# Transformer stack with recurrence, mixture of experts, sparse and cross attention

A Trainium2 kernel in raw Bass, and a series of changes to it. Each change is traced through the code, then its result is given.

The kernel runs a stack of attention, linear recurrence, mixture-of-experts, cross-attention, feed-forward and convolution layers on 256 tokens, with weights streamed through a ring of 12 slots. In the expert section, each pass serves up to 64 tokens of one expert: the vector engine builds selection matrices, the tensor engine gathers tokens and runs the gate and up matmuls into `PS[4]` and `PS[5]` and the down matmuls into `PS[7]`. The scalar engine copies `PS[7]` to `yT`, the tensor engine transposes it back into `PS[4]` and `PS[5]`, the scalar and vector engines copy these to `ytok`, and scatter matmuls add the result to `PS[0]` to `PS[3]`. A runtime branch picks two experts per loop trip, or one expert in four token blocks. The engines run separate instruction streams, ordered only by counting semaphores; most waits in the expert section use the pass number n.

## The inputs

The reference program's inputs, by name, type and shape:

~~~text
x: float32 [1, 256, 1024]
norm1_g: float32 [1, 1024]
w_in: float32 [1, 1024, 1792]
q_norm_g: float32 [1, 64]
k_norm_g: float32 [1, 64]
conv_w: float32 [1, 4, 512]
conv_b: float32 [1, 512]
lru_wa: float32 [1, 2, 8, 64, 64]
lru_ba: float32 [1, 2, 512]
lru_wi: float32 [1, 2, 8, 64, 64]
lru_bi: float32 [1, 2, 512]
lru_lam: float32 [1, 2, 512]
attn_out_g: float32 [1, 512]
lru_out_g: float32 [1, 512]
w_out: float32 [1, 1024, 1024]
norm2_g: float32 [1, 1024]
w_router: float32 [1, 1024, 32]
b_router: float32 [1, 32]
w_gate: float32 [1, 32, 1024, 1024]
b_gate: float32 [1, 32, 1024]
w_up: float32 [1, 32, 1024, 1024]
b_up: float32 [1, 32, 1024]
w_down: float32 [1, 32, 1024, 1024]
b_down: float32 [1, 32, 1024]
final_g: float32 [1024]
mem_2: float32 [1, 256, 1024]
norm_mix_2: float32 [2, 1024]
norm_cross_2: float32 [2, 1024]
norm_mem_2: float32 [2, 1024]
norm_ffn_2: float32 [2, 1024]
w_in_ab_2: float32 [1, 1024, 3152]
a_q_norm_2: float32 [1, 128]
a_k_norm_2: float32 [1, 128]
pool_w_2: float32 [1, 4, 128, 128]
pool_scale_2: float32 [1, 512]
w_out_ab_2: float32 [1, 1024, 1024]
conv_w_in_2: float32 [1, 1024, 2048]
conv_b_in_2: float32 [1, 2048]
conv_dw_w_2: float32 [1, 31, 1024]
conv_dw_b_2: float32 [1, 1024]
conv_ln_g_2: float32 [1, 1024]
conv_ln_b_2: float32 [1, 1024]
conv_w_out_2: float32 [1, 1024, 1024]
cross_wq_2: float32 [2, 1024, 1024]
cross_wk_2: float32 [2, 1024, 1024]
cross_wv_2: float32 [2, 1024, 1024]
cross_q_norm_2: float32 [2, 256]
cross_k_norm_2: float32 [2, 256]
cross_wo_2: float32 [2, 1024, 1024]
ffn_w_gate_2: float32 [2, 1024, 2816]
ffn_w_up_2: float32 [2, 1024, 2816]
ffn_w_down_2: float32 [2, 2816, 1024]
~~~

## The kernel

This version passes the check below. Parts that the changes do not touch are left out, as marked.

~~~python
from contextlib import ExitStack
import numpy as np
import concourse.bass as bass
from concourse import mybir
F32 = mybir.dt.float32
I32 = mybir.dt.int32
ALU = mybir.AluOpType
ACT = mybir.ActivationFunctionType
AX = mybir.AxisListType.X
P = 128
T = 256
D = 1024
C = D // P
UNIT = 2048
RING = 12
E = 32
SLOT = 64
BLOCKS = T // SLOT
FF2 = 2816
NG = FF2 // 256
TAPS = 31
ROUNDS = 64 // 8
FAR = -3.0e38
TAKEN = -3.4e38
PLAN = [("lru_x", 2), ("q", 2), ("kv", 1), ("lru_gate", 2), ("lru_w", 1), ("w_out", 4), ("moe", 12 * E),
# ... lines 26 to 29 left out
AT = {}
N_UNITS = 0
# ... lines 32 to 35 left out
VECS = [("norm1", 8), ("norm2", 8), ("final", 8), ("mix0", 8), ("mix1", 8), ("cross0", 8), ("cross1", 8),
# ... lines 37 to 40 left out
VAT = {}
NV = 0
# ... lines 43 to 45 left out
TABLES = [("cos1", T), ("sin1", T), ("cos2", T), ("sin2", T), ("cos3", T), ("sin3", T), ("rot1", P),
          ("rot2", P), ("rot3", P), ("ident", P), ("ones", P), ("heads", P), ("before", P), ("iota", T),
          ("far", 2 * T), ("rcount", 64)]
TAT = {}
NT = 0
# ... lines 51 to 53 left out
RES = {1: 0, 4: 1, 5: 2, 6: 3, 7: 4, 8: 5}
def ffn_gate_unit(g):
    return 3 * g - 1 if g else 0
class Chain:
    def __init__(self, eng, sem, offset=0):
        self.eng, self.sem, self.offset, self.n = eng, sem, offset, 0
    def mark(self, ins):
        ins.then_inc(self.sem, 1)
        self.n += 1
    def settle(self):
        self.eng.wait_ge(self.sem, self.offset + self.n)
    def link(self, ins):
        self.mark(ins)
        self.settle()
def build(nc, x, mem, stream, vecs, tables, moe_b, b_down, w_router, b_router, out):
    with ExitStack() as ctx:
        def sb(name, shape, dt=F32):
            return ctx.enter_context(nc.sbuf_tensor(name, shape, dt))
        def sem(name):
            return ctx.enter_context(nc.semaphore(name))
# ... lines 74 to 77 left out
        B = sb("B", [P, 12560])
# ... lines 79 to 95 left out
        PS = [ctx.enter_context(nc.psum_tensor(f"bank{i}", [P, 512], F32)) for i in range(8)]
        def V(name, i=0, n=1):
            return vec[:, VAT[name] + i:VAT[name] + i + n]
        def tb(name):
            return tab[:, TAT[name]:TAT[name] + dict(TABLES)[name]]
        def reg(a, *shape, rows=P):
            n = int(np.prod(shape))
            v = B[0:rows, a:a + n]
            if len(shape) == 2:
                return v.rearrange("p (a b) -> p a b", a=shape[0])
            if len(shape) == 3:
                return v.rearrange("p (a b c) -> p a b c", a=shape[0], b=shape[1])
            return v
        def two(bank):
            return PS[bank][:, :].rearrange("p (a t) -> p a t", a=2)
        def over(ap, n):
            return ap.unsqueeze(1).broadcast_to((P, n, ap.shape[-1]))
        def along(ap, n):
            return ap.unsqueeze(2).broadcast_to((ap.shape[0], ap.shape[1], n))
# ... lines 115 to 135 left out
        G = reg(7680, 2, E + 1)
# ... lines 137 to 144 left out
        GT = reg(8192, T, rows=E)
# ... lines 146 to 172 left out
        NDIAG = 6
# ... lines 174 to 189 left out
        S = {n: sem(n) for n in names}
        moe_sem_names = """sel_ready selT_mm selT_ready xs_mm xs_ready early_a early_b early_d sig_in sig_ready
            h_ready y_ready tr_mm ylo_ready yhi_ready scat_mm chain""".split()
        M = {path: {n: sem(f"{path}_{n}") for n in moe_sem_names} for path in ("one", "all")}
        class Path:
            def __init__(self, name):
                self.name = name
                self.s = M[name]
                self.passes = 2 if name == "one" else BLOCKS
                self.iters = E // 2 if name == "one" else E
            def number(self, i, q):
                return i * self.passes + q
            def expert(self, i, q):
                return i * 2 + q if self.name == "one" else i
            def following(self, i, q):
                if self.name == "one":
                    return i * 2 + q + 1, 0
                return (i, q + 1) if q + 1 < BLOCKS else (i + 1, 0)
            def releases(self, q):
                return self.name == "one" or q == BLOCKS - 1
            def await_part(self, eng, i, q, part, units):
                if self.releases(q):
                    eng.wait_ge(S["units_done"], self.expert(i, q) * 12 + (AT["moe"] + units))
                else:
                    eng.wait_ge(self.s[f"early_{part}"], i * (BLOCKS - 1) + (q + 1))
        PATHS = (Path("one"), Path("all"))
# ... lines 216 to 256 left out
        def _(pe):
            def tile(u, t, n=P):
                return ring[:, u % RING, t * P:t * P + n]
            def await_unit(u):
                pe.wait_ge(landed[u % RING], 16 * (u // RING + 1))
# ... lines 262 to 270 left out
            def stat_pair(n, j):
                pe.wait_ge(S["sq_ready"], 4 * n + j + 1)
                for c in (2 * j, 2 * j + 1):
                    mm = pe.matmul(PS[4][:, 0:T], tb("ones"), sq[:, c, :], start=(c == 0), stop=(c == C - 1))
                if j == 3:
                    mm.then_inc(S["stat_mm"], 1)
            def output_linear(first, rhs, n, ready=None):
                for j in range(4):
                    stationary(first + j, two(j), rhs, ready if j == 0 else None)
                    if j and n is not None:
                        stat_pair(n, j - 1)
                if n is not None:
                    stat_pair(n, 3)
            def heads(first, count, score, output):
                def scores(a):
                    if a - first >= 2:
                        pe.wait_ge(S["exp_done"], a - 1)
                    score(a, two(2 + a % 2)).then_inc(S["score_mm"], 1)
# ... lines 289 to 342 left out
            for n in range(8):
                if n < 2:
                    pe.wait_ge(S["lgate_ready"], n + 1)
                else:
                    pe.wait_ge(S["lru_ev"], n - 1)
                for c in range(2):
                    mm = pe.matmul(two(n % 2)[:, c, :], tile(u, 2 * n + c), xc[:, 2 * (n % 2) + c, :],
                                   start=True, stop=True)
                mm.then_inc(S["lru_mm"] if n < 7 else S["units_done"], 1)
            def score1(a, bank):
                pe.wait_ge(S["qn_ready"], 3)
                for b in range(2):
                    mm = pe.matmul(bank[:, b, :], qg[:, a % 4, b * P:(b + 1) * P], kz[:, a // 4, :],
                                   start=True, stop=True)
                return mm
            def output1(a, bank):
                for kb in range(2):
                    mm = pe.matmul(bank[:, 0, :], vt1[:, kb, :], pT[:, a % 2, kb, :], start=(kb == 0),
                                   stop=(kb == 1))
                return mm
# ... lines 363 to 376 left out
                    mm = pe.matmul(PS[5][:, tk * E:(tk + 1) * E], xn[:, k, tk * P:(tk + 1) * P], wr[:, k, :],
                                   start=(k == 0), stop=(k == C - 1))
            mm.then_inc(S["rout_mm"], 1)
            for g in range(4):
                bank = PS[6 + g % 2]
                if g >= 2:
                    pe.wait_ge(S["tok_ready"], g - 1)
                for c in range(4):
                    mm = pe.transpose(bank[:, c * P:(c + 1) * P],
                                      xn[:, 4 * (g % 2) + c, (g // 2) * P:(g // 2 + 1) * P], tb("ident"))
                mm.then_inc(S["tok_mm"], 1)
            for c in range(C):
                mm = pe.matmul(PS[c // 2][:, (c % 2) * T:(c % 2 + 1) * T], tb("ident"), xT[:, c, :],
                               start=(c % 2 == 0), stop=False, skip_group_check=True)
            pe.wait_ge(S["mask_ready"], 1)
            cp = PS[5][:, 64:64 + 3 * E].rearrange("p (a e) -> p a e", a=3)
            pe.matmul(cp[:, 0, :], tb("before"), msk[:, 0, :], start=True, stop=True)
            for g, w in ((1, "before"), (2, "ones")):
                pe.matmul(cp[:, g, :], tb("ones"), msk[:, 0, :], start=True, stop=False)
                mm = pe.matmul(cp[:, g, :], tb(w), msk[:, 1, :], start=False, stop=True)
            mm.then_inc(S["cnt_mm"], 1)
            pe.wait_ge(S["lg_ready"], 3)
            for tk in range(2):
                mm = pe.transpose(PS[4][0:E, tk * P:(tk + 1) * P], G[:, tk, 0:E], tb("ident"))
            mm.then_inc(S["gt_mm"], 1)
            def select_T(path, n, s):
                pe.wait_ge(path.s["sel_ready"], n + 1)
                for tk in range(2):
                    mm = pe.matmul(PS[6][0:SLOT, tk * P:(tk + 1) * P], selg[s][:, tk, :], tb("ident"),
                                   start=True, stop=True)
                mm.then_inc(path.s["selT_mm"], 1)
            def gather(path, n, s):
                pe.wait_ge(path.s["selT_ready"], n + 1)
                for c in range(C):
                    for tk in range(2):
                        mm = pe.matmul(PS[6][:, c * SLOT:(c + 1) * SLOT], xtok[:, tk, c * P:(c + 1) * P],
                                       sel[s][:, tk, :], start=(tk == 0), stop=(tk == 1))
                mm.then_inc(path.s["xs_mm"], 1)
            def experts(path):
                pe.sem_inc(path.s["scat_mm"], 1)
                select_T(path, 0, 0)
                gather(path, 0, 0)
                with pe.Fori(0, path.iters) as i:
                    for q in range(path.passes):
                        n, s = path.number(i, q), q % 2
                        e = path.expert(i, q)
                        frees = path.releases(q)
                        pe.wait_ge(path.s["xs_ready"], n + 1)
                        for half in range(2):
                            pe.wait_ge(path.s["yhi_ready" if half else "ylo_ready"], n + 1)
                            for kind in range(2):
                                for pair in range(2):
                                    j = 4 * half + 2 * kind + pair
                                    pe.wait_ge(landed[j], e * 16 + 16 * (AT["moe"] // RING + 1))
                                    for m in range(2):
                                        at = (4 * kind + 2 * pair + m) * SLOT
                                        for k in range(C):
                                            mm = pe.matmul(PS[4 + half][:, at:at + SLOT], tile(j, m * C + k),
                                                           xs[s][:, k, :], start=(k == 0), stop=(k == C - 1))
                                    if frees:
                                        mm.then_inc(S["units_done"], 1)
                            if not frees:
                                mm.then_inc(path.s["early_b" if half else "early_a"], 1)
                            if half == 0:
                                select_T(path, n + 1, 1 - s)
                        gather(path, n + 1, 1 - s)
                        for d in range(4):
                            j = 8 + d
                            pe.wait_ge(landed[j], e * 16 + 16 * (AT["moe"] // RING + 1))
                            if d % 2 == 0:
                                pe.wait_ge(path.s["h_ready"], n * 2 + (d // 2 + 1))
                            if d == 0:
                                pe.wait_ge(path.s["y_ready"], n + 1)
                            for kk in range(2):
                                for m in range(C):
                                    mm = pe.matmul(PS[7][:, m * SLOT:(m + 1) * SLOT], tile(j, kk * C + m),
                                                   hT[:, 2 * d + kk, :], start=(d == kk == m == 0),
                                                   stop=(d == 3 and kk == 1), skip_group_check=True)
                            if frees:
                                mm.then_inc(S["units_done"], 1)
                        if not frees:
                            mm.then_inc(path.s["early_d"], 1)
                        pe.wait_ge(path.s["y_ready"], n + 2)
                        for m in range(C):
                            mm = pe.matmul(PS[4 + m // 4][0:SLOT, (m % 4) * P:(m % 4 + 1) * P], yT[:, m, :],
                                           tb("ident"), start=True, stop=True)
                        mm.then_inc(path.s["tr_mm"], 1)
                        pe.wait_ge(path.s["ylo_ready"], n + 2)
                        pe.wait_ge(path.s["yhi_ready"], n + 2)
                        for c in range(C):
                            mm = pe.matmul(PS[c // 2][:, (c % 2) * T:(c % 2 + 1) * T],
                                           ytok[:, c * P:(c + 1) * P], selgT[s][:, :], start=False, stop=False,
                                           skip_group_check=True)
                        mm.then_inc(path.s["scat_mm"], 1)
            pe.wait_ge(S["flag_ready"], 1)
            pe.wait_ge(S["tok_ready"], 4)
            pe.wait_ge(S["gt_ready"], 1)
            most = pe.value_load(flag[0:1, 0:1], min_val=0, max_val=T)
            with pe.If(most < SLOT + 1):
                experts(PATHS[0])
            with pe.Else():
                experts(PATHS[1])
            pe.wait_ge(S["bd_loaded"], 16)
            for c in range(C):
                mm = pe.matmul(PS[c // 2][:, (c % 2) * T:(c % 2 + 1) * T], bd[:, c * P:(c + 1) * P], GT[:, :],
                               start=False, stop=True, skip_group_check=True)
                if c % 2:
                    mm.then_inc(S["moe_mm"], 1)
            for n in (2, 3):
                for j in range(4):
                    stat_pair(n, j)
            for j in range(4):
                stationary(AT["iq"] + j, two(j), xn, (S["xn_ready"], 24) if j == 0 else None)
            u = AT["ikiw"]
            await_unit(u)
            for k in range(C):
                pe.matmul(PS[5][:, 0:T], tile(u, k), xn[:, k, :], start=(k == 0), stop=(k == C - 1))
            for b in range(2):
                for k in range(C):
                    mm = pe.matmul(PS[5][:, T + 16 * b:T + 16 * b + 16], xn[:, k, b * P:(b + 1) * P],
                                   ring[:, u % RING, C * P + 16 * k:C * P + 16 * k + 16],
                                   start=(k == 0), stop=(k == C - 1))
            mm.then_inc(S["units_done"], 1)
            for j in range(5):
                pe.wait_ge(S["iq_ready"], j + 1)
                if j >= 2:
                    pe.wait_ge(S["iqrot_read"], j - 1)
                if j < 4:
                    pe.matmul(two(6 + j % 2), tb("rot3"), iqr[:, 2 * j:2 * j + 2, :], start=True, stop=True)\
                        .then_inc(S["iqrot_mm"], 1)
                else:
                    pe.matmul(PS[6][:, 0:T], tb("rot3"), tv[:, 0, 0:T], start=True, stop=True)\
                        .then_inc(S["iqrot_mm"], 1)
            def index_scores(h):
                pe.wait_ge(S["iqn_ready"], 5)
                if h >= 2:
                    pe.wait_ge(S["relu_ready"], h - 1)
                for b in range(2):
                    mm = pe.matmul(two(h % 2)[:, b, :], iqr[:, h // 2, b * P:(b + 1) * P], iz[:, h % 2, :],
                                   start=True, stop=True)
                mm.then_inc(S["iscore_mm"], 1)
# ... lines 518 to 550 left out
            def score2(a, bank):
                pe.wait_ge(S["dqn_ready"], 4)
                h = a - 8
                for b in range(2):
                    mm = pe.matmul(bank[:, b, :], dqk[:, h, b * P:(b + 1) * P], dqk[:, 4 + h, :],
                                   start=True, stop=True)
                return mm
            def output2(a, bank):
                h = a - 8
                for kb in range(2):
                    mm = pe.matmul(bank[:, 0, :], dv[:, kb, h * P:(h + 1) * P], pT[:, a % 2, kb, :],
                                   start=(kb == 0), stop=(kb == 1))
                return mm
# ... lines 564 to 568 left out
            def cross(l):
# ... lines 570 to 577 left out
                for side, first, rhs, ready in ((0, ck, memn, (S["memn_ready"], 8 * l)),
                                                (1, cq, xn, (S["xn_ready"], 8 * (4 + 3 * l)))):
                    base = 8 * l + 4 * side
                    for j in range(4):
                        if j >= 2 or side:
                            pe.wait_ge(S["ck_raw"], base + j - 1 if j >= 2 else base)
                        stationary(first + j, two(2 + j % 2), rhs, ready if j == 0 else None)
                        if j:
                            head_sum(base + j - 1)
# ... lines 587 to 609 left out
                def output(a, bank):
                    h = (a - 12) % 4
                    for c in range(2):
                        for kb in range(2):
                            mm = pe.matmul(bank[:, c, :], cvt[:, kb, 256 * h + c * P:256 * h + (c + 1) * P],
                                           pT[:, a % 2, kb, :], start=(kb == 0), stop=(kb == 1))
                    return mm
# ... lines 617 to 620 left out
            def head_sum(p):
                pe.wait_ge(S["cksq_ready"], p + 1)
                if p:
                    pe.wait_ge(S["ckstd_ready"], p)
                for c in range(2):
                    mm = pe.matmul(PS[5][:, T:2 * T], tb("ones"), tsq[:, p % 2, c * T:(c + 1) * T],
                                   start=(c == 0), stop=(c == 1))
                mm.then_inc(S["ckstat_mm"], 1)
            def ffn(l):
                first, n = AT[f"ffn{l}"], 8 * (5 + 3 * l)
                at = [first]
                for g in range(NG):
                    for kind in range(2):
                        bank = 4 + 2 * (g % 2) + kind
                        if g >= 2:
                            pe.wait_ge(S["f_h"], NG * l + g - 1)
                        stationary(at[0], two(bank), xn, (S["xn_ready"], n) if g == kind == 0 else None)
                        at[0] += 1
                    if g:
# ... lines 640 to 657 left out
            for j in range(8):
                if j >= 4:
                    pe.wait_ge(S["hp_ready"], j - 3)
                stationary(AT["conv_in"] + j, two(j % 4), xn, (S["xn_ready"], 48) if j == 0 else None)
            for c in range(4):
                pe.wait_ge(S["hp_ready"], c + 1)
# ... lines 664 to 668 left out
            for c in range(C):
                if c < 4:
                    pe.wait_ge(S["hc_pe"], c + 1)
                else:
                    pe.wait_ge(S["hc_dve"], c - 3)
                mm = pe.matmul(PS[0][:, 0:T], tb("ones"), hc[:, c, :], start=(c == 0), stop=(c == C - 1))
# ... lines 675 to 685 left out
        def _(act):
            chain = Chain(act, S["act_chain"])
            def f(out_, in_, fn, **kw):
                return act.activation(out_, in_, fn, **kw)
            def squares(n, j, sem_=None, value=None, src=None):
# ... lines 691 to 694 left out
                elif n == 2:
                    act.wait_ge(S["xmoe_ready"], j + 1)
                else:
                    act.wait_ge(S["res_ready"], 4 * RES[n] + j + 1)
                f(sq[:, 2 * j:2 * j + 2, :], xT[:, 2 * j:2 * j + 2, :], ACT.Square).then_inc(S["sq_ready"], 1)
            def deviation(n, eps):
                act.wait_ge(S["stat_mm"], n + 1)
                f(std[:, 0:T], PS[4][:, 0:T], ACT.Sqrt, scale=1.0 / D, bias=V(eps)).then_inc(S["std_ready"], 1)
            def norm(n, eps="eps6"):
                for j in range(4):
                    squares(n, j)
                deviation(n, eps)
# ... lines 707 to 754 left out
            for n in range(8):
                d, kind, j = n // 4, (n // 2) % 2, n % 2
                if n < 7:
                    act.wait_ge(S["lru_mm"], n + 1)
                else:
                    act.wait_ge(S["units_done"], AT["lru_w"] + 1)
                for c in range(2):
                    ch = 2 * j + c
                    last = f((ii if kind else rr)[:, 4 * d + ch, :], two(n % 2)[:, c, :], ACT.Sigmoid,
                             bias=V("lru_b", 8 * kind + 4 * d + ch))
                last.then_inc(S["lru_ev"], 1)
# ... lines 766 to 768 left out
                f(th[:, n, :], rr[:, n, :], ACT.Tanh, scale=small[:, 24 + n:25 + n])
            chain.mark(f(gtmp[:, :, :], lgate[:, :, :], ACT.Square))
            chain.settle()
            for n in range(8):
                last = f(rr[:, n, :], rr[:, n, :], ACT.Exp, scale=small[:, 8 + n:9 + n])
            last.then_inc(S["lgsq_ready"], 1)
            act.wait_ge(S["m_ready"], 1)
            f(th[:, :, :], th[:, :, :], ACT.Sqrt).then_inc(S["mult_ready"], 1)
            act.wait_ge(S["ginner_ready"], 1)
            f(gtmp[:, :, :], gtmp[:, :, :], ACT.Sigmoid, scale=2.0 * float(np.sqrt(2.0 / np.pi)))\
                .then_inc(S["gsig_ready"], 1)
            heads(0, 8, 0.125, lambda a: two(2 + a % 2),
                  lambda a, bank: f(at1[64 * (a // 4):64 * (a // 4) + 64, a % 4, :],
                                    bank[64 * (a // 4):64 * (a // 4) + 64, 0, :], ACT.Copy))
            act.wait_ge(S["o_ready"], 8)
            f(sq[:, 0:4, :], at1[:, :, :], ACT.Square).then_inc(S["osq_ready"], 1)
            act.wait_ge(S["lru_ready"], 1)
            f(sq[:, 4:8, :], xc[:, :, :], ACT.Square).then_inc(S["osq_ready"], 1)
            act.wait_ge(S["ostat_mm"], 2)
            f(std[:, :], PS[0][:, :], ACT.Sqrt, scale=1.0 / 512, bias=V("eps5")).then_inc(S["ostd_ready"], 1)
            norm(1, "eps5")
            for g in range(4):
                act.wait_ge(S["tok_mm"], g + 1)
                f(xtok[:, g // 2, 512 * (g % 2):512 * (g % 2) + 512], PS[6 + g % 2][:, :], ACT.Copy)\
                    .then_inc(S["tok_ready"], 1)
            act.wait_ge(S["lg_ready"], 2)
            for tk in range(2):
                last = f(exr[:, tk, :], lg[:, tk, 0:E], ACT.Exp, bias=gs[:, tk:tk + 1])
            last.then_inc(S["gex_ready"], 1)
            act.wait_ge(S["gt_mm"], 1)
            f(GT[:, :], PS[4][0:E, 0:T], ACT.Copy).then_inc(S["gt_ready"], 1)
            def prepare_T(path, n, s):
                act.wait_ge(path.s["selT_mm"], n + 1)
                f(selgT[s][:, :], PS[6][0:SLOT, 0:T], ACT.Copy).then_inc(path.s["selT_ready"], 1)
            def prepare_x(path, n, s):
                act.wait_ge(path.s["xs_mm"], n + 1)
                f(xs[s][:, :, :], PS[6][:, :].rearrange("p (c n) -> p c n", c=C), ACT.Copy)\
                    .then_inc(path.s["xs_ready"], 1)
            def experts(path):
                act.sem_inc(path.s["y_ready"], 1)
                act.sem_inc(path.s["ylo_ready"], 1)
                prepare_T(path, 0, 0)
                prepare_x(path, 0, 0)
                with act.Fori(0, path.iters) as i:
                    for q in range(path.passes):
                        n, s = path.number(i, q), q % 2
                        def swish(half):
                            act.wait_ge(path.s["sig_in"], n * 2 + (half + 1))
                            f(sig[half][:, :, :], gu[half][:, 0:4, :], ACT.Sigmoid, scale=1.702)\
                                .then_inc(path.s["sig_ready"], 1)
                        act.wait_ge(path.s["scat_mm"], n + 1)
                        prepare_T(path, n + 1, 1 - s)
                        swish(0)
                        prepare_x(path, n + 1, 1 - s)
                        swish(1)
                        path.await_part(act, i, q, "d", 12)
                        f(yT[:, :, :], PS[7][:, :].rearrange("p (c n) -> p c n", c=C), ACT.Copy)\
                            .then_inc(path.s["y_ready"], 1)
                        act.wait_ge(path.s["tr_mm"], n + 1)
                        f(ytok[:, 0:512], PS[4][0:SLOT, :], ACT.Copy).then_inc(path.s["ylo_ready"], 1)
            act.wait_ge(S["flag_ready"], 1)
            most = act.value_load(flag[0:1, 0:1], min_val=0, max_val=T)
            with act.If(most < SLOT + 1):
                experts(PATHS[0])
            with act.Else():
                experts(PATHS[1])
            for j in range(4):
                act.wait_ge(S["moe_mm"], j + 1)
                f(xT[:, 2 * j:2 * j + 2, :], two(j), ACT.Copy).then_inc(S["xmoe_ready"], 1)
            norm(2, "eps5")
            norm(3)
            act.wait_ge(S["pads_ready"], 8)
            for j in range(4):
                act.wait_ge(S["units_done"], AT["iq"] + j + 1)
                f(iqr[:, 2 * j:2 * j + 2, :], two(j), ACT.Copy).then_inc(S["iq_ready"], 1)
            act.wait_ge(S["units_done"], AT["ikiw"] + 1)
            f(tv[:, 0, 0:T], PS[5][:, 0:T], ACT.Copy).then_inc(S["iq_ready"], 1)
            f(iw[:, :, :], PS[5][:, T:T + 32].rearrange("p (a b) -> p a b", a=2), ACT.Copy, scale=1.0 / 32)\
                .then_inc(S["iw_ready"], 1)
            def relu(h):
                act.wait_ge(S["iscore_mm"], h + 1)
                if h >= 2:
                    act.wait_ge(S["relu_used"], h - 1)
                f(rl[h % 2][:, :, :], two(h % 2), ACT.Relu).then_inc(S["relu_ready"], 1)
            for j in range(4):
                act.wait_ge(S["units_done"], AT["dq"] + j + 1)
                if j >= 2:
                    act.wait_ge(S["dstat_mm"], j - 1)
                if j == 0:
                    act.wait_ge(S["iqn_ready"], 4)
                f(tsq[:, j % 2, :], PS[2 + j % 2][:, :], ACT.Square).then_inc(S["dsq_ready"], 1)
                f(dqk[:, 2 * j:2 * j + 2, :], two(2 + j % 2), ACT.Identity, scale=V("aq" if j < 2 else "ak"))\
                    .then_inc(S["dqk_ready"], 1)
                for h in range(4 * j, 4 * j + 4):
# ... lines 863 to 913 left out
            def ffn(l):
                for g in range(NG):
                    act.wait_ge(S["units_done"], AT[f"ffn{l}"] + ffn_gate_unit(g) + 1)
                    f(fs[g % 2][:, :, :], two(4 + 2 * (g % 2)), ACT.Sigmoid).then_inc(S["f_sig"], 1)
# ... lines 918 to 951 left out
        def _(dve):
# ... lines 953 to 955 left out
            def norm(n, gain, dst):
                dve.wait_ge(S["std_ready"], n + 1)
                link(dve.reciprocal(rinv[:, 0:T], std[:, 0:T]))
                for k in range(C):
                    stt(dst[:, k, :], xT[:, k, :], V(gain, k), rinv[:, 0:T], ALU.mult, ALU.mult)\
                        .then_inc(S["xn_ready"], 1)
            def residual(first):
                for j in range(4):
                    dve.wait_ge(S["units_done"], first + j + 1)
                    tt(xT[:, 2 * j:2 * j + 2, :], two(j), xT[:, 2 * j:2 * j + 2, :], ALU.add)\
                        .then_inc(S["res_ready"], 1)
            def heads(first, count, scale, between=None, sparse=False):
                def maxima(a):
# ... lines 969 to 978 left out
                    link(dve.tensor_reduce(mx[:, :], bank, AX, ALU.max))
                    ts(small[:, 2 * (a % 2):2 * (a % 2) + 2], mx[:, :], -1.0 if sparse else -scale, None, ALU.mult)\
                        .then_inc(S["nmax_ready"], 1)
                def divide(a):
# ... lines 983 to 1028 left out
            def rotated(src, rot, n, dst, cos, sin):
                link(tt(tv[:, 0, 0:n * T].rearrange("p (a t) -> p a t", a=n), src, over(tb(cos), n), ALU.mult))
                link(tt(tv[:, 1, 0:n * T].rearrange("p (a t) -> p a t", a=n), rot, over(tb(sin), n), ALU.mult))
                return tt(dst, tv[:, 0, 0:n * T].rearrange("p (a t) -> p a t", a=n),
                          tv[:, 1, 0:n * T].rearrange("p (a t) -> p a t", a=n), ALU.add)
# ... lines 1034 to 1071 left out
            for k in range(C):
                src, g = (at1, "attn_g") if k < 4 else (xc, "lru_g")
                stt(xn[:, k, :], src[:, k % 4, :], V(g, k % 4), rinv[:, T * (k // 4):T * (k // 4) + T],
                    ALU.mult, ALU.mult).then_inc(S["mixed_ready"], 1)
            residual(AT["w_out"])
            norm(1, "norm2", xn)
            dve.wait_ge(S["rout_mm"], 1)
            dve.wait_ge(S["pads_ready"], 6)
            tt(lg[:, :, 0:E], PS[5][:, 0:2 * E].rearrange("p (a e) -> p a e", a=2), over(br[:, :], 2), ALU.add)\
                .then_inc(S["lg_ready"], 1)
            dve.wait_ge(S["lg_ready"], 1)
            for tk in range(2):
                mark(dve.max(m8[:, tk, :], lg[:, tk, 0:E]))
            settle()
            ts(gs[:, 0:2].unsqueeze(2), m8[:, :, 0:1], -1.0, None, ALU.mult).then_inc(S["lg_ready"], 1)
            link(dve.memset(m8[:, :, 4:8], 3.0e38))
            for tk in range(2):
                mark(dve.match_replace(lg2[:, tk, 0:E + 4], m8[:, tk, :], lg[:, tk, 0:E + 4], FAR))
            settle()
            ts(msk[:, :, :], lg2[:, :, 0:E], 0.9 * FAR, None, ALU.is_le).then_inc(S["mask_ready"], 1)
            dve.wait_ge(S["mask_ready"], 1)
            dve.wait_ge(S["gex_ready"], 1)
            link(tt(exr[:, :, :], exr[:, :, :], msk[:, :, :], ALU.mult))
            link(dve.tensor_reduce(gs[:, 2:4], exr[:, :, :], AX, ALU.add))
            link(dve.reciprocal(gs[:, 2:4], gs[:, 2:4]))
            tt(G[:, :, 0:E], exr[:, :, :], along(gs[:, 2:4], E), ALU.mult).then_inc(S["lg_ready"], 1)
            dve.wait_ge(S["cnt_mm"], 1)
            cp = PS[5][:, 64:64 + 3 * E].rearrange("p (a e) -> p a e", a=3)
            link(stt(key[:, :, 0:E], cp[:, 0:2, :], 1.0, msk[:, :, :], ALU.add, ALU.mult))
            link(ts(key[:, :, 0:E], key[:, :, 0:E], -1.0, None, ALU.add))
            link(dve.tensor_reduce(cnt[:, 0:1], cp[:, 2, :], AX, ALU.max))
            dve.tensor_copy(flag[:, :], cnt[:, 0:1]).then_inc(S["flag_ready"], 1)
            def select(path, e, b, n, s, loop):
                io = tb("iota")[:, b * SLOT:(b + 1) * SLOT]
                for tk in range(2):
                    k_, g_ = key[:, tk, bass.ds(e, 1)], G[:, tk, bass.ds(e, 1)]
                    ts(sel[s][:, tk, :], io, k_, None, ALU.is_equal)
                    last = ts(selg[s][:, tk, :], io, k_, g_, ALU.is_equal, ALU.mult)
                last.then_inc(path.s["sel_ready"], 1)
            def experts(path):
                dve.sem_inc(path.s["yhi_ready"], 1)
                select(path, 0, 0, 0, 0, False)
                LINKS = 8
                with dve.Fori(0, path.iters) as i:
                    mlink = Chain(dve, path.s["chain"], i * (LINKS * path.passes))
                    for q in range(path.passes):
                        n, s = path.number(i, q), q % 2
                        e = path.expert(i, q)
                        ne, nb = path.following(i, q)
                        select(path, ne, nb, n + 1, 1 - s, True)
                        for half in range(2):
                            path.await_part(dve, i, q, "b" if half else "a", 8 if half else 4)
                            g8 = gu[half]
                            bias = mbias[:, bass.ds(e * 16 + 8 * half, 8)]
                            bk = PS[4 + half][:, :].rearrange("p (c n) -> p c n", c=8)
                            mlink.link(tt(g8[:, :, :], bk, along(bias, SLOT), ALU.add))
                            ts(g8[:, 0:4, :], g8[:, 0:4, :], 7.0, None, ALU.min)\
                                .then_inc(path.s["sig_in"], 1)
                            mlink.link(ts(g8[:, 4:8, :], g8[:, 4:8, :], 7.0, -7.0, ALU.min, ALU.max))
                            mlink.link(ts(g8[:, 4:8, :], g8[:, 4:8, :], 1.0, None, ALU.add))
                            mlink.link(tt(g8[:, 4:8, :], g8[:, 4:8, :], g8[:, 0:4, :], ALU.mult))
                            dve.wait_ge(path.s["sig_ready"], n * 2 + (half + 1))
                            if half == 0:
                                dve.wait_ge(path.s["y_ready"], n + 1)
                            tt(hT[:, 4 * half:4 * half + 4, :], g8[:, 4:8, :], sig[half][:, :, :], ALU.mult)\
                                .then_inc(path.s["h_ready"], 1)
                        dve.wait_ge(path.s["tr_mm"], n + 1)
                        dve.tensor_copy(ytok[:, 512:1024], PS[5][0:SLOT, :]).then_inc(path.s["yhi_ready"], 1)
                    assert mlink.n == LINKS * path.passes
            dve.wait_ge(S["flag_ready"], 1)
            dve.wait_ge(S["router_loaded"], 48)
            most = dve.value_load(flag[0:1, 0:1], min_val=0, max_val=T)
            with dve.If(most < SLOT + 1):
                experts(PATHS[0])
            with dve.Else():
                experts(PATHS[1])
            norm(2, "final", xT)
            norm(3, "mix0", xn)
            for j in range(5):
                dve.wait_ge(S["iqrot_mm"], j + 1)
                if j < 4:
                    pair = iqr[:, 2 * j:2 * j + 2, :]
                    cs = iqt
                    if j:
                        dve.wait_ge(S["iqn_ready"], j)
                    link(tt(cs[:, :, :], pair, over(tb("cos3"), 2), ALU.mult))
                    tt(tsq[:, 0, :].rearrange("p (a t) -> p a t", a=2), two(6 + j % 2), over(tb("sin3"), 2),
                       ALU.mult).then_inc(S["iqrot_read"], 1)
                    dve.wait_ge(S["iqrot_read"], j + 1)
                    tt(pair, cs[:, :, :], tsq[:, 0, :].rearrange("p (a t) -> p a t", a=2), ALU.add)\
                        .then_inc(S["iqn_ready"], 1)
                else:
                    dve.wait_ge(S["iqn_ready"], 4)
                    link(tt(iqt[:, 0, :], tv[:, 0, 0:T], tb("cos3"), ALU.mult))
                    tt(iqt[:, 1, :], PS[6][:, 0:T], tb("sin3"), ALU.mult).then_inc(S["iqrot_read"], 1)
                    dve.wait_ge(S["iqrot_read"], 5)
                    dve.wait_ge(S["pads_ready"], 8)
                    tt(iz[0:64, 0, :], iqt[0:64, 0, :], iqt[0:64, 1, :], ALU.add)
                    tt(iz[64:128, 1, :], iqt[64:128, 0, :], iqt[64:128, 1, :], ALU.add)\
                        .then_inc(S["iqn_ready"], 1)
            dve.wait_ge(S["iw_ready"], 1)
            def add_index(h):
                dve.wait_ge(S["relu_ready"], h + 1)
                for b in range(2):
                    if h == 0:
                        last = ts(sc[:, b, :], rl[0][:, b, :], iw[:, b, 0:1], None, ALU.mult)
                    else:
                        if b == 0:
                            dve.wait_ge(S["relu_used"], h)
# ... lines 1181 to 1201 left out
            for g in range(4):
                w = w2 if g % 2 else w1
                mark(tt(iqt[:, 0, 16 * g:16 * g + 16], w[:, g, 16:32], rc[:, g, :], ALU.mult))
                link(stt(iqt[:, 1, :], w[:, g, 16:272], 0.5 ** (g + 1), up[:, g, 16:272], ALU.mult, ALU.subtract))
# ... lines 1206 to 1221 left out
            def memory(l):
                if l == 0:
                    dve.wait_ge(S["mstd_ready"], 1)
                    link(dve.reciprocal(rmem, rmem))
                dve.wait_ge(S["mem_loaded"], 16 * (l + 1))
                for k in range(C):
                    stt(memn[:, k, :], memT[l][:, k, :], V(f"mem{l}", k), rmem, ALU.mult, ALU.mult)\
                        .then_inc(S["memn_ready"], 1)
            def cross_norms(l, side, dst):
                for j in range(4):
                    p = 8 * l + 4 * side + j
                    dve.wait_ge(S["ckstd_ready"], p + 1)
                    link(dve.reciprocal(rinv[:, T:2 * T], std[:, T:2 * T]))
                    pair = dst[:, 2 * j:2 * j + 2, :]
                    tt(pair, pair, over(rinv[:, T:2 * T], 2), ALU.mult).then_inc(S["ckn_ready"], 1)
            def cross(l):
                norm(4 + 3 * l, f"cross{l}", xn)
                memory(l)
                cross_norms(l, 0, ckn)
                cross_norms(l, 1, cqn)
                heads(12 + 4 * l, 4, 1.0 / 16)
                residual(AT[f"co{l}"])
                norm(5 + 3 * l, f"ffn{l}", xn)
# ... lines 1245 to 1265 left out
            for t in range(TAPS):
                for c in range(4, C):
# ... lines 1268 to 1270 left out
                    elif t < TAPS - 1:
                        dve.wait_ge(S["dve_chain"], chain.n - 3)
                        mark(stt(hc[:, c, :], hp[:, c, t:t + T], w, hc[:, c, :], ALU.mult, ALU.add))
                    else:
                        settle()
                        stt(hc[:, c, :], hp[:, c, t:t + T], w, hc[:, c, :], ALU.mult, ALU.add)\
# ... lines 1277 to 1296 left out
def columns(v):
    return v.reshape(-1, P).T
def stationary_units(w):
    n = w.shape[1] // 256
    return w.reshape(C, P, n, 2, P).transpose(2, 1, 3, 0, 4).reshape(n, P, UNIT)
def row_units(w):
    kk = UNIT // w.shape[1]
    n = w.shape[0] // (P * kk)
    return w.reshape(n, kk, P, w.shape[1]).transpose(0, 2, 1, 3).reshape(n, P, UNIT)
def lay_out_stream(a):
    s = np.zeros((N_UNITS, P, UNIT), np.float32)
    def put(name, units):
        s[AT[name]:AT[name] + len(units)] = units
# ... lines 1310 to 1325 left out
    for e in range(E):
        g, u = (stationary_units(a[n][0, e]) for n in ("w_gate", "w_up"))
        for half in range(2):
            moe[e, 4 * half:4 * half + 2] = g[2 * half:2 * half + 2]
            moe[e, 4 * half + 2:4 * half + 4] = u[2 * half:2 * half + 2]
        moe[e, 8:12] = row_units(a["w_down"][0, e])
    w = a["w_in_ab_2"][0]
# ... lines 1333 to 1359 left out
def lay_out_vectors(a):
    v = np.zeros((P, NV), np.float32)
    def put(name, m):
        v[:, VAT[name]:VAT[name] + m.shape[1]] = m
# ... lines 1364 to 1384 left out
    return v
def rotary(heads_at, half, inv, positions):
    cos, sin, rot = np.ones((P, T), np.float32), np.zeros((P, T), np.float32), np.zeros((P, P), np.float32)
    for start, pos in zip(heads_at, positions):
        ang = inv[:, None].astype(np.float32) * pos[None, :].astype(np.float32)
        for i in range(half):
            lo, hi = start + i, start + half + i
            cos[lo] = cos[hi] = np.cos(ang[i])
            sin[lo] = sin[hi] = np.sin(ang[i])
            rot[hi, lo] = -1.0
            rot[lo, hi] = 1.0
    return cos, sin, rot
def lay_out_tables():
    t = np.zeros((P, NT), np.float32)
    def put(name, m):
        t[:, TAT[name]:TAT[name] + m.shape[1]] = m
# ... lines 1401 to 1423 left out
def token_chunks(m):
    return np.ascontiguousarray(m[0].T.reshape(C, P, T).transpose(1, 0, 2))
def kernel(**inputs):
# ... lines 1427 to 1442 left out
    args = [nc.dram_tensor(f"in_{n}", v.shape, mybir.dt.from_np(v.dtype), kind="ExternalInput").ap()
            for n, v in arrays.items()]
    out = nc.dram_tensor("out_y", (P, C, T), F32, kind="ExternalOutput").ap()
# ... lines 1446 to 1450 left out
~~~

## The check

Each version is built for the chip and then run in the instruction-level simulator with its race detector on. The run must end, and the outputs must be finite and agree with the reference within bounds. A version can fail by a data race (a PSUM bank conflict among them), a semaphore race, a deadlock, NaN or inf, wrong values, a read of memory that it has not written, or a refusal by the build. The simulator fills memory that was never written with NaN and refuses most reads of bytes that still belong to an earlier tile.

## Change 1, to the kernel above

~~~diff
--- before.py
+++ after.py
@@ -413,7 +413,6 @@
                                        sel[s][:, tk, :], start=(tk == 0), stop=(tk == 1))
                 mm.then_inc(path.s["xs_mm"], 1)
             def experts(path):
-                pe.sem_inc(path.s["scat_mm"], 1)
                 select_T(path, 0, 0)
                 gather(path, 0, 0)
                 with pe.Fori(0, path.iters) as i:
@@ -423,7 +422,7 @@
                         frees = path.releases(q)
                         pe.wait_ge(path.s["xs_ready"], n + 1)
                         for half in range(2):
-                            pe.wait_ge(path.s["yhi_ready" if half else "ylo_ready"], n + 1)
+                            pe.wait_ge(path.s["yhi_ready" if half else "ylo_ready"], n)
                             for kind in range(2):
                                 for pair in range(2):
                                     j = 4 * half + 2 * kind + pair
@@ -446,7 +445,7 @@
                             if d % 2 == 0:
                                 pe.wait_ge(path.s["h_ready"], n * 2 + (d // 2 + 1))
                             if d == 0:
-                                pe.wait_ge(path.s["y_ready"], n + 1)
+                                pe.wait_ge(path.s["y_ready"], n)
                             for kk in range(2):
                                 for m in range(C):
                                     mm = pe.matmul(PS[7][:, m * SLOT:(m + 1) * SLOT], tile(j, kk * C + m),
@@ -456,13 +455,13 @@
                                 mm.then_inc(S["units_done"], 1)
                         if not frees:
                             mm.then_inc(path.s["early_d"], 1)
-                        pe.wait_ge(path.s["y_ready"], n + 2)
+                        pe.wait_ge(path.s["y_ready"], n + 1)
                         for m in range(C):
                             mm = pe.matmul(PS[4 + m // 4][0:SLOT, (m % 4) * P:(m % 4 + 1) * P], yT[:, m, :],
                                            tb("ident"), start=True, stop=True)
                         mm.then_inc(path.s["tr_mm"], 1)
-                        pe.wait_ge(path.s["ylo_ready"], n + 2)
-                        pe.wait_ge(path.s["yhi_ready"], n + 2)
+                        pe.wait_ge(path.s["ylo_ready"], n + 1)
+                        pe.wait_ge(path.s["yhi_ready"], n + 1)
                         for c in range(C):
                             mm = pe.matmul(PS[c // 2][:, (c % 2) * T:(c % 2 + 1) * T],
                                            ytok[:, c * P:(c + 1) * P], selgT[s][:, :], start=False, stop=False,
@@ -805,8 +804,6 @@
                 f(xs[s][:, :, :], PS[6][:, :].rearrange("p (c n) -> p c n", c=C), ACT.Copy)\
                     .then_inc(path.s["xs_ready"], 1)
             def experts(path):
-                act.sem_inc(path.s["y_ready"], 1)
-                act.sem_inc(path.s["ylo_ready"], 1)
                 prepare_T(path, 0, 0)
                 prepare_x(path, 0, 0)
                 with act.Fori(0, path.iters) as i:
@@ -816,7 +813,7 @@
                             act.wait_ge(path.s["sig_in"], n * 2 + (half + 1))
                             f(sig[half][:, :, :], gu[half][:, 0:4, :], ACT.Sigmoid, scale=1.702)\
                                 .then_inc(path.s["sig_ready"], 1)
-                        act.wait_ge(path.s["scat_mm"], n + 1)
+                        act.wait_ge(path.s["scat_mm"], n)
                         prepare_T(path, n + 1, 1 - s)
                         swish(0)
                         prepare_x(path, n + 1, 1 - s)
@@ -1109,7 +1106,6 @@
                     last = ts(selg[s][:, tk, :], io, k_, g_, ALU.is_equal, ALU.mult)
                 last.then_inc(path.s["sel_ready"], 1)
             def experts(path):
-                dve.sem_inc(path.s["yhi_ready"], 1)
                 select(path, 0, 0, 0, 0, False)
                 LINKS = 8
                 with dve.Fori(0, path.iters) as i:
@@ -1132,7 +1128,7 @@
                             mlink.link(tt(g8[:, 4:8, :], g8[:, 4:8, :], g8[:, 0:4, :], ALU.mult))
                             dve.wait_ge(path.s["sig_ready"], n * 2 + (half + 1))
                             if half == 0:
-                                dve.wait_ge(path.s["y_ready"], n + 1)
+                                dve.wait_ge(path.s["y_ready"], n)
                             tt(hT[:, 4 * half:4 * half + 4, :], g8[:, 4:8, :], sig[half][:, :, :], ALU.mult)\
                                 .then_inc(path.s["h_ready"], 1)
                         dve.wait_ge(path.s["tr_mm"], n + 1)
~~~

The change removes the four opening `sem_inc` calls on `scat_mm`, `y_ready`, `ylo_ready` and `yhi_ready` and lowers by one every shown wait on them. Two things are to be checked: whether each lowered wait still names the same producing pass for `yT`, `ytok`, `hT` and `selgT`, and whether first-pass writes to `PS[4]`, `PS[5]` and `PS[7]` follow all earlier reads of those banks.

After the diff each of the four semaphores gains exactly one increment per pass: `scat_mm` from the last scatter matmul, `y_ready` from the copy of `PS[7]` into `yT`, `ylo_ready` and `yhi_ready` from the two `ytok` copies. Pass n leaves each at n + 1, where the opening call had made it n + 2. A wait for `n + 1` therefore names pass n, so transposing follows this pass's `yT` and the scatter this pass's `ytok`. A wait for `n` names pass n - 1, the one that `hT` and `selgT` were tied to before.

With n = 0 the waits for `n` ask for 0. Ahead of `experts` the tensor engine waits for `S["flag_ready"]` 1, `S["tok_ready"]` 4 and `S["gt_ready"]` 1. The `GT` copy, which reads `PS[4]`, raises `gt_ready`. The flag copy raises `flag_ready` after both `cp` reads of `PS[5]`, each closed by `link`. The fourth `xtok` copy, which reads `PS[7]`, completes `tok_ready`. All three banks have been read before the first expert matmul.

Verdict: it passes the check.

Result: the version passed the check.

## Change 2, to the kernel above

~~~diff
--- before.py
+++ after.py
@@ -446,7 +446,7 @@
                             if d % 2 == 0:
                                 pe.wait_ge(path.s["h_ready"], n * 2 + (d // 2 + 1))
                             if d == 0:
-                                pe.wait_ge(path.s["y_ready"], n + 1)
+                                pe.wait_ge(path.s["y_ready"], n)
                             for kk in range(2):
                                 for m in range(C):
                                     mm = pe.matmul(PS[7][:, m * SLOT:(m + 1) * SLOT], tile(j, kk * C + m),
~~~

The change lowers by one the `y_ready` count that the tensor engine awaits before the first down-projection matmul of a pass, leaving the opening increments alone. Two things are to be checked: whether the copy of `PS[7]` into `yT` from the preceding pass ends before `PS[7]` is overwritten, and whether the first pass writes `PS[7]` only after the `xtok` copies have read it.

`y_ready` stands at 1 after `act.sem_inc(path.s["y_ready"], 1)` and gains 1 per pass from the activation that copies `PS[7]` into `yT`. The copy of pass n - 1 brings it to n + 1, and the lowered wait asks only for n. Yet in pass n - 1 the tensor engine has gone through `pe.wait_ge(path.s["y_ready"], n + 2)` ahead of its transposing matmuls. With that pass's number the line asks for n + 1, which is the very increment of that copy. The tensor stream reaches pass n's down matmuls only behind that wait, so `PS[7]` has been read out.

In pass 0 the lowered wait asks for 0. The `xtok` copies read `PS[6 + g % 2]`, which is `PS[7]` for g = 1 and g = 3, and each of the four copies adds 1 to `S["tok_ready"]`. The tensor engine executes `pe.wait_ge(S["tok_ready"], 4)` before it enters `experts`. Both reads of `PS[7]` are over before the first down matmul writes it.

Verdict: it passes the check.

Result: the version passed the check.

## Change 3, to the kernel above

~~~diff
--- before.py
+++ after.py
@@ -1132,7 +1132,7 @@
                             mlink.link(tt(g8[:, 4:8, :], g8[:, 4:8, :], g8[:, 0:4, :], ALU.mult))
                             dve.wait_ge(path.s["sig_ready"], n * 2 + (half + 1))
                             if half == 0:
-                                dve.wait_ge(path.s["y_ready"], n + 1)
+                                dve.wait_ge(path.s["y_ready"], n)
                             tt(hT[:, 4 * half:4 * half + 4, :], g8[:, 4:8, :], sig[half][:, :, :], ALU.mult)\
                                 .then_inc(path.s["h_ready"], 1)
                         dve.wait_ge(path.s["tr_mm"], n + 1)
~~~

The change lowers by one the `y_ready` count that the vector engine awaits before it writes the first half of `hT` in each pass. Two things are to be checked: whether the preceding pass's matmuls have finished reading `hT` before it is overwritten, and whether the first pass's write to `hT` is ordered after every earlier use of those bytes.

The readers of `hT` are the 4 × 2 × 8 = 64 down matmuls of a pass, and the transposing matmuls that raise `tr_mm` come after them in the tensor stream. The vector engine's last wait in pass n - 1 is `dve.wait_ge(path.s["tr_mm"], n + 1)`, which there asks for n, and `tr_mm` has no opening increment, so the n-th one belongs to pass n - 1. The Trainium skill's page "TensorE: Matmul & The Clock Gate" states that matmuls complete in program order. All 64 reads are therefore over before the vector engine begins pass n.

In pass 0 the old wait was met by `act.sem_inc(path.s["y_ready"], 1)`. The wait just above the changed one asks for `sig_ready` 1, raised by the sigmoid of `swish(0)`, which stands behind that `sem_inc` on the scalar engine. `path.await_part` has also waited for the half-0 gate and up matmuls of the first pass, behind all earlier tensor work. The first write to `hT` keeps every order that the old count gave it.

Verdict: it passes the check.

Result: the version passed the check.

## Change 4, to the kernel above

~~~diff
--- before.py
+++ after.py
@@ -423,7 +423,7 @@
                         frees = path.releases(q)
                         pe.wait_ge(path.s["xs_ready"], n + 1)
                         for half in range(2):
-                            pe.wait_ge(path.s["yhi_ready" if half else "ylo_ready"], n + 1)
+                            pe.wait_ge(path.s["yhi_ready" if half else "ylo_ready"], n)
                             for kind in range(2):
                                 for pair in range(2):
                                     j = 4 * half + 2 * kind + pair
~~~

The change lowers by one the `ylo_ready` and `yhi_ready` counts that the tensor engine awaits before each half of the gate and up matmuls. Two things are to be checked: whether both `ytok` copies of the preceding pass have read `PS[4]` and `PS[5]` before these matmuls overwrite them, and whether the first pass writes those banks after the `GT` copy and the `cp` reads.

`ylo_ready` and `yhi_ready` each start at 1 from their opening `sem_inc` and gain 1 per pass, from the copies of `PS[4][0:SLOT, :]` and `PS[5][0:SLOT, :]` into `ytok`. The copies of pass n - 1 bring both to n + 1, one more than the lowered wait asks. Before its scatter, however, pass n - 1 of the tensor engine executes `pe.wait_ge(path.s["ylo_ready"], n + 2)` and the same for `yhi_ready`. With that pass's number both ask for n + 1. The gate and up matmuls of pass n stand behind that scatter in the same stream, so both banks have been copied out.

At n = 0 the lowered waits ask for 0. The `GT` copy reads `PS[4]` and raises `S["gt_ready"]`. The two `cp` reads of `PS[5]`, into `key` and `cnt`, are each closed by `link`, and only then does the copy into `flag` raise `S["flag_ready"]`. The tensor engine waits for 1 on both before `experts`, so its first writes to the banks follow those reads.

Verdict: it passes the check.

Result: the version passed the check.

## Change 5, to the kernel above

~~~diff
--- before.py
+++ after.py
@@ -816,7 +816,7 @@
                             act.wait_ge(path.s["sig_in"], n * 2 + (half + 1))
                             f(sig[half][:, :, :], gu[half][:, 0:4, :], ACT.Sigmoid, scale=1.702)\
                                 .then_inc(path.s["sig_ready"], 1)
-                        act.wait_ge(path.s["scat_mm"], n + 1)
+                        act.wait_ge(path.s["scat_mm"], n)
                         prepare_T(path, n + 1, 1 - s)
                         swish(0)
                         prepare_x(path, n + 1, 1 - s)
~~~

The change lowers by one the `scat_mm` count that the scalar engine awaits at the top of each pass, before `prepare_T`. Two things are to be checked: whether the preceding pass's scatter matmuls have read `selgT[1 - s]` before `prepare_T` overwrites it, and whether they have read `ytok[:, 0:512]` before the scalar engine writes it again.

`path.passes` is 2 or 4, so s alternates from pass to pass, and `selgT[1 - s]` was last read by the scatter of pass n - 1. `prepare_T(path, n + 1, 1 - s)` itself waits for `selT_mm` to reach n + 2. That count is 1 from `select_T(path, 0, 0)` plus 1 per pass, so the tensor engine supplies it in pass n, by `select_T(path, n + 1, 1 - s)` after half 0. The scatter of pass n - 1 is earlier in that stream, and the Trainium skill's page "TensorE: Matmul & The Clock Gate" has matmuls start and complete in program order. The scatter is over before `selgT[1 - s]` is written, even though the `scat_mm` wait now asks for one less.

The scalar engine writes `ytok[:, 0:512]` after `act.wait_ge(path.s["tr_mm"], n + 1)`. The increment that satisfies it is on the last transposing matmul of pass n, again behind the scatter of pass n - 1. The reads of `ytok` have ended too.

Verdict: it passes the check.

Result: the version passed the check.
